# A change to a kernel

A Trainium2 kernel in Tile. Each change is traced through the code before it is run; then its result is given, and at the end why.

## The inputs

From the reference program:

~~~python
D_MODEL = 1024
BATCH = 1
SEQ = 256
DEPTH = 2
D_MLSTM = D_MODEL
N_MLSTM_HEADS = 4
MLSTM_HEAD_DIM = D_MLSTM // N_MLSTM_HEADS
D_CONV = D_MODEL
N_CONV_GROUPS = 8
D_MIX = D_MLSTM + D_CONV
D_IN_PROJ = 2 * D_MLSTM + 2 * D_CONV
MLSTM_CONV_K = 4
CONFORMER_CONV_K = 31
CHUNK = 128
D_FF = 4 * D_MODEL
N_ADA = 6
EPS = 1e-6
DEPTH_2 = 1
MEM_LEN = 256
RMS_EPS = 1e-6
NEG_INF = -1e30
FORCE = 1e6
POOL_WINDOWS = (2, 4, 8, 16)
POOL_GROUPS = len(POOL_WINDOWS)
POOL_GROUP_DIM = D_MODEL // 8
POOL_WIDTH = POOL_GROUPS * POOL_GROUP_DIM
NSA_HEADS = 16
NSA_KV_HEADS = 4
NSA_GROUP = NSA_HEADS // NSA_KV_HEADS
HEAD_DIM = 64
NSA_WIDTH = NSA_HEADS * HEAD_DIM
KV_WIDTH = NSA_KV_HEADS * HEAD_DIM
CMP_LEN = 32
CMP_STRIDE = 16
SEL_BLOCK = 64
N_SELECT = 16
WINDOW = 512
NSA_Q_BLOCK = 64
X_HEADS = 4
X_HEAD_DIM = 128
X_WIDTH = X_HEADS * X_HEAD_DIM
N_BUCKETS = 32
MAX_DISTANCE = 128
PEER_HEADS = 8
N_KEYS = 128
N_EXPERTS = N_KEYS * N_KEYS
PEER_QDIM = 256
PEER_HALF = PEER_QDIM // 2
def setup_inputs(seed=0):
    out = dict(first_inputs(seed))
    for name, value in second_inputs(seed + 1).items():
        if name != "x":
            out[name + "_2"] = value
    return out
def setup_inputs(seed=0):
    import zlib
    import numpy as np
    out = dict(_drawn_inputs(seed))
    spreads = {}
    factors = {'b_conv_m': 5.224,
     'g_mh': 3.716,
     'b_dw': 3.966,
     'g_cn': 2.967,
     'b_cn': 8.0,
     'pe_k_2': 64.0,
     'g_mem_2': 8.0,
     'g_ffn_2': 5.874,
     'rel_bias_2': 3.061,
     'pool_scale_2': 3.895}
    for name, (base, spread) in spreads.items():
        noise = np.random.default_rng([zlib.crc32(name.encode()), seed]).standard_normal(out[name].shape)
        drawn = base * np.exp(spread * noise) if base else spread * noise
        out[name] = __import__('jax').numpy.asarray(drawn.astype(out[name].dtype))
    for name, factor in factors.items():
        out[name] = (out[name] * factor).astype(out[name].dtype)
    return out
~~~

## The kernel

This version passes the check below. Parts that the changes do not touch are left out, as marked.

~~~python
import math
from contextlib import ExitStack
import concourse.bass as bass
import concourse.tile as tile
from concourse import mybir
from concourse._compat import with_exitstack
F32 = mybir.dt.float32
F32R = mybir.dt.float32r
U32 = mybir.dt.uint32
AF = mybir.ActivationFunctionType
OP = mybir.AluOpType
PSUM = bass.MemoryType.PSUM
P = 128
T = 256
D = 1024
KC = 8
L1 = 2
N_B = 101
STORE = 72
EPS = 1e-6
COLS = {}
NCOL = 0
for _l in range(L1):
    for _n, _w in (("b_ada", 48), ("g_pre_mix", 8), ("g_post_mix", 8), ("g_pre_mlp", 8), ("g_post_mlp", 8),
                   ("b_conv_m", 8), ("g_mh", 8), ("b_dw", 8), ("g_cn", 8), ("b_cn", 8),
                   ("w_conv_m", 32), ("w_dw", 256), ("b_gi", 1), ("b_gf", 1)):
        COLS[_n, _l] = (NCOL, _w)
        NCOL += _w
for _n, _w in (("c", 8), ("g_mix_2", 8), ("pool_scale_2", 4), ("g_mem_2", 8), ("g_ffn_2", 8), ("g_final_2", 8)):
    COLS[_n] = (NCOL, _w)
    NCOL += _w
CONST = {}
NCONST = 0
for _n, _w in (("ident", 128), ("sel_i", 128), ("sel_f", 128), ("sel_b", 512), ("diag", 32), ("has", 1), ("rcnt", 64)):
    CONST[_n] = (NCONST, _w)
    NCONST += _w
class Stream:
    RAW, HI, LO = 4, 4, 3
    def __init__(self, nc, pool):
        self.nc, self.pool = nc, pool
        self.units = []
        self.n_dma = self.n_hi = self.n_lo = self.n_use = 0
        self.raw, self.hi, self.lo = {}, {}, {}
        self.sub = nc.vector
    def add(self, ap):
        self.units.append(ap)
    def pump(self):
        nc, n = self.nc, len(self.units)
        while True:
            moved = False
            while self.n_dma < n and self.n_dma < self.n_lo + self.RAW:
                t = self.pool.tile([P, KC, P], F32, name="wraw", tag="wraw", bufs=self.RAW)
                nc.sync.dma_start(t, self.units[self.n_dma])
                self.raw[self.n_dma] = t
                self.n_dma += 1
                moved = True
            i = self.n_hi
            if i < self.n_dma and i < self.n_use + self.HI:
                self.hi[i] = self.pool.tile([P, KC, P], F32R, name="whi", tag="whi", bufs=self.HI)
                nc.scalar.copy(self.hi[i], self.raw[i])
                self.n_hi += 1
                moved = True
            i = self.n_lo
            if i < self.n_hi and i < self.n_use + self.LO:
                self.lo[i] = self.pool.tile([P, KC, P], F32R, name="wlo", tag="wlo", bufs=self.LO)
                self.sub.tensor_tensor(out=self.lo[i], in0=self.raw.pop(i), in1=self.hi[i].bitcast(F32),
                                       op=OP.subtract)
                self.n_lo += 1
                moved = True
            if not moved:
                break
    def next(self):
        self.pump()
        i = self.n_use
        assert i < self.n_lo
        self.n_use += 1
        return self.hi.pop(i), self.lo.pop(i)
@with_exitstack
def build(ctx: ExitStack, tc: tile.TileContext, A, out, stop=None):
    nc = tc.nc
    ctx.enter_context(tc.manual_schedule())
    ADA = 3.0
    const = ctx.enter_context(tc.tile_pool(name="const", bufs=1))
    wp = ctx.enter_context(tc.tile_pool(name="wp", bufs=1))
    act = ctx.enter_context(tc.tile_pool(name="act", bufs=11))
    sm = ctx.enter_context(tc.tile_pool(name="sm", bufs=2))
    ps = ctx.enter_context(tc.tile_pool(name="ps", bufs=1, space=PSUM))
    dram = ctx.enter_context(tc.tile_pool(name="dram", bufs=1, space=bass.MemoryType.DRAM))
    b1_stack = ExitStack()
    b1 = b1_stack.enter_context(tc.tile_pool(name="b1", bufs=1))
    def big(name, shape=(P, KC, T), dt=F32):
        return act.tile(list(shape), dt, name=name, tag="act")
    def small(name, n=T, bufs=2):
        return sm.tile([P, n], F32, name=name, tag=name, bufs=bufs)
    def mm_bank():
        return ps.tile([P, 512], F32, name="mm", tag="mm", bufs=2)
    def aux_bank():
        return ps.tile([P, 512], F32, name="aux", tag="aux", bufs=2)
    def acc_bank():
        return ps.tile([P, 512], F32, name="acc", tag="acc", bufs=4)
    mm = nc.tensor.matmul
    sc = nc.scalar
    ve = nc.vector
    cols = const.tile([P, NCOL], F32, name="cols")
    nc.sync.dma_start(cols, A["cols"])
    def col(name, l=None, i=0, n=1):
        o, w = COLS[(name, l)] if l is not None else COLS[name]
        return cols[:, o + i:o + i + n]
    x = const.tile([P, KC, T], F32, name="x")
    nc.sync.dma_start(x, A["xT"])
    cst = const.tile([P, NCONST], F32, name="cst")
    nc.sync.dma_start(cst, A["cst"])
    def cc(name, i=0, n=None):
        o, w = CONST[name]
        return cst[:, o + i:o + i + (n or w)]
    ident = cc("ident")
    eps = const.tile([P, 1], F32, name="eps")
    nc.gpsimd.memset(eps, EPS)
    ones = {}
    for d in (1, 128, 256):
        ones[d] = const.tile([P, P], F32, name=f"ones{d}")
        nc.gpsimd.memset(ones[d], 1.0 / d)
    table = [None]
    def tab(name):
        if table[0] != name:
            sc.preload_act_table_set(name)
            table[0] = name
    LNEXP, SILU, EXP = "natural_log_exp_and_others", "silu_and_others", "exp_and_others"
    pending = []
    def flush():
        while pending:
            pending.pop(0)()
    def split_chunk(src, hi, lo):
        sc.copy(hi, src)
        pending.append(lambda: ve.tensor_tensor(out=lo, in0=src, in1=hi.bitcast(F32), op=OP.subtract))
    later = []
    def run_later():
        while later:
            later.pop(0)()
    bgq, fillq = [], []
    credit = [0.0]
    def bg(budget):
        credit[0] += budget
        while bgq and credit[0] > 0:
            try:
                credit[0] -= next(bgq[0]) or 1.0
            except StopIteration:
                bgq.pop(0)
        if not bgq:
            credit[0] = 0.0
    def fill(n):
        while n > 0 and fillq:
            try:
                next(fillq[0])
                n -= 1
            except StopIteration:
                fillq.pop(0)
    def finish(g):
        for _ in g:
            pass
    ws = Stream(nc, wp)
    def three(o, hi, lo, rhs, start, stop):
        xh, xl = rhs
        mm(o, hi, xh, start=start, stop=False)
        mm(o, hi, xl, start=False, stop=False)
        mm(o, lo, xh, start=False, stop=stop)
    def unit(rhs, o, start, stop):
        flush()
        hi, lo = ws.next()
        for k in range(KC):
            three(o, hi[:, k, :], lo[:, k, :], rhs[k], start and k == 0, stop and k == KC - 1)
            if k == 3:
                run_later()
    def unit_pair(rhs, outs):
        flush()
        w = [ws.next() for _ in outs]
        for k in range(KC):
            for o, (hi, lo) in zip(outs, w):
                three(o, hi[:, k, :], lo[:, k, :], rhs[k], k == 0, k == KC - 1)
            if k == 3:
                run_later()
    def pairs(hi, lo):
        return [(hi[:, k, :], lo[:, k, :]) for k in range(KC)]
    def sum_acc(o, sq, k):
        mm(o[:, :T], ones[1], sq, start=k == 0, stop=k == KC - 1)
    def rstd_of(o):
        r = small("rs_r")
        tab(LNEXP)
        sc.activation(r, o[:, :T], AF.Ln, bias=eps, scale=1.0 / D)
        sc.activation(r, r, AF.Exp, scale=-0.5)
        return r
    def sumsq(src):
        o = aux_bank()
        for k in range(KC):
            q = small("sq", bufs=2)
            sc.activation(q, src[:, k, :], AF.Square)
            sum_acc(o, q, k)
        return o
# ... lines 199 to 213 left out
    def premod(l, g, isc):
        s = b1.tile([P, KC], F32, name="premod", tag="premod", bufs=2)
        ve.scalar_tensor_tensor(out=s, in0=mods[l][:, isc * 8:isc * 8 + 8], scalar=1.0, in1=col(g, l, n=8),
                                op0=OP.add, op1=OP.mult)
        return s
    def gated(l, g, igt):
        s = b1.tile([P, KC], F32, name="gated", tag="gated", bufs=2)
        ve.tensor_tensor(out=s, in0=mods[l][:, igt * 8:igt * 8 + 8], in1=col(g, l, n=8), op=OP.mult)
        return s
    def evict_y(o, y, k, gcol, so):
        q = small("sq", bufs=2)
        sc.activation(q, o, AF.Square)
        sc.activation(y[:, k, :], o, AF.Identity, scale=gcol[:, k:k + 1])
        later.append(lambda: sum_acc(so, q, k))
    def residual(y, so):
        run_later()
        r = rstd_of(so)
        fill(2)
        o = aux_bank()
        for k in range(KC):
            t = small("ta", bufs=3)
# ... lines 235 to 243 left out
    csil = const.tile([P, KC], F32, name="csil")
    sc.activation(csil, col("c", n=8), AF.Silu)
    crep = const.tile([P, KC, 32], F32, name="crep")
    ve.tensor_copy(crep, csil[:, :, None].to_broadcast([P, KC, 32]))
    mods = [const.tile([P, 48], F32, name=f"mod{l}") for l in range(L1)]
    def ada(l, part, bank, ahead, eng):
        wt = {}
        def load(n):
            if n < 4:
                wt[n] = big("wada", (P, 2, D))
                eng.dma_start(wt[n], A["w_ada"][l, 2 * n * P:2 * (n + 1) * P, part * D:(part + 1) * D].rearrange(
                    "(a p) d -> p a d", a=2))
        for n in range(ahead):
            load(n)
        yield ADA
        o = bank()
        for n in range(4):
            w = wt.pop(n)
            for a in range(2):
                for g in range(4):
                    mm(o[32 * g:32 * g + 32, 0:T], crep[:, 2 * n + a, :], w[:, a, g * T:(g + 1) * T],
                       start=n == 0 and a == 0, stop=n == 3 and a == 1, tile_position=(0, 32 * g))
            load(n + ahead)
            yield ADA
        row = b1.tile([P, 512], F32, name="wide", tag="wide", bufs=3)
        sc.copy(row[:, 0:T], o[:, 0:T])
        yield 1.0
        tr = bank()
        for b in range(2):
            nc.tensor.transpose(tr[:, b * P:(b + 1) * P], row[:, b * P:(b + 1) * P], ident)
        m = mods[l][:, part * 8:(part + 1) * 8]
        src = tr[:, 0:T].rearrange("p (b g r) -> p g b r", b=2, g=4)[:, :, :, 0]
        ve.tensor_tensor(out=m.rearrange("p (g b) -> p g b", b=2), in0=src,
                         in1=col("b_ada", l, part * 8, 8).rearrange("p (g b) -> p g b", b=2), op=OP.add)
        yield 1.0
    rvd = dram.tile([16, 384], F32, name="rvd")
    def bias_rows():
        relx = b1.tile([33, 16], F32, name="relx")
        nc.gpsimd.memset(relx[32:33, :], -1e30)
        nc.sync.dma_start(relx[0:32, :], A["rel"])
        oh = b1.tile([P, 512], F32, name="wide", tag="wide", bufs=3)[0:33, 0:384]
        nc.sync.dma_start(oh, A["buckets"])
        o = aux_bank()
        mm(o[0:16, 0:384], relx, oh, start=True, stop=True)
        rv = b1.tile([P, 512], F32, name="wide", tag="wide", bufs=3)[0:16, 0:384]
        ve.tensor_copy(rv, o[0:16, 0:384])
        nc.gpsimd.dma_start(rvd, rv)
    memo = {}
    def memory_prep():
        mt = big("mem")
        nc.gpsimd.dma_start(mt, A["memT"])
        yield
        o = aux_bank()
        for k in range(KC):
            q = small("sq", bufs=2)
# ... lines 299 to 310 left out
            split_chunk(t, hi[:, k, :], lo[:, k, :])
            if k % 2:
                yield
        memo["h"] = pairs(hi, lo)
        memo["kv"] = big("mkv", (P, 2, 4, T))
        yield
    def memory_keys():
        for c in range(4):
            o = mm_bank()
            hi, lo = ws.next()
            for k in range(KC):
                three(o[:, :T], hi[:, k, :], lo[:, k, :], memo["h"][k], k == 0, k == KC - 1)
                if k % 2:
                    yield
            sc.copy(memo["kv"][:, 0, c, :], o[:, :T])
    def memory_values():
        outs = [mm_bank(), mm_bank()]
        for _ in token_major(memo["h"], outs, 4, 512):
            yield
        for s in range(2):
            sc.copy(memo["kv"][:, 1, 2 * s:2 * s + 2, :].rearrange("p a b -> p (a b)"), outs[s])
    def token_major(rhs, outs, n_units, n):
        per = 1024 // n
        for u in range(n_units):
            hi, lo = ws.next()
            h2 = hi.rearrange("p a b -> p (a b)")
            l2 = lo.rearrange("p a b -> p (a b)")
            for s in range(2):
                for i in range(per):
                    k = u * per + i
                    xh, xl = rhs[k][0][:, s * P:(s + 1) * P], rhs[k][1][:, s * P:(s + 1) * P]
                    wh, wl = h2[:, i * n:(i + 1) * n], l2[:, i * n:(i + 1) * n]
                    o = outs[s][:, 0:n]
                    mm(o, xh, wh, start=k == 0, stop=False)
                    mm(o, xh, wl, start=False, stop=False)
                    mm(o, xl, wh, start=False, stop=k == KC - 1)
                    if n == 512 or i % 2:
                        yield
    if stop is None or stop < 2:
        for l in range(L1 if stop is None else stop + 1):
            for u in range(54):
                ws.add(A["wA"][l, u])
            if l == 1 and stop is None:
                for u in range(4):
                    ws.add(A["wB"][u])
            for u in range(54, 118):
                ws.add(A["wA"][l, u])
    if stop is None or stop >= 2:
        for u in range(4 if stop is None else 0, N_B):
            ws.add(A["wB"][u])
        for j in range(STORE):
            ws.add(A["pu"][j])
        for j in range(P):
            if j + STORE < P:
                ws.add(A["pu"][j + STORE])
            ws.add(A["pv"][:, j, :].rearrange("i (c d) -> i c d", c=KC))
    apad = [b1.tile([P, 288], F32, name=f"apad{i}") for i in range(2)]
    xpad = [b1.tile([P, 3 + T], F32, name=f"xpad{i}") for i in range(3)]
    for t in apad + xpad:
        nc.gpsimd.memset(t, 0.0)
    cvd = [dram.tile([D, 288], F32, name=f"cvd{l}") for l in range(L1)]
    def layer(l, xo):
        h = modulated(x, xo, premod(l, "g_pre_mix", 1), mods[l][:, 0:8], l == 0)
        tab(SILU)
        wg = b1.tile([P, 24, 32], F32, name="wg", tag="wg", bufs=1)
        nc.gpsimd.dma_start(wg, A["wg"][l])
        if l == 0:
            bgq.extend(ada(0, n, acc_bank, 2, nc.gpsimd) for n in (2, 3, 4))
        else:
            bgq.extend(ada(1, n, acc_bank, 2, nc.gpsimd) for n in (2, 3, 4, 5))
        win = {}
        def conv_load(c):
            if c >= KC:
                return
            r = b1.tile([P, 4, 284], F32, name="cwin", tag="cwin", bufs=2)
            src = cvd[l][:, :]
            for j in range(4):
                nc.sync.dma_start(r[32 * j:32 * j + 32],
                                    bass.AP(tensor=src.tensor, offset=src.offset + c * P * 288 + j,
                                            ap=[[288, 32], [32 * 288, 4], [1, 284]]))
            t = b1.tile([P, 32, 32], F32, name="ctap", tag="ctap", bufs=2)
            nc.gpsimd.tensor_tensor(out=t, in0=col("w_dw", l, c * 32, 32)[:, :, None].to_broadcast([P, 32, 32]),
                                    in1=cc("diag")[:, None, :].to_broadcast([P, 32, 32]), op=OP.mult)
            win[c] = (r, t)
        def conv31(c):
            o = aux_bank()
            r, t = win.pop(c)
            for k in range(8):
                for g in range(4):
                    mm(o[32 * g:32 * g + 32, 0:T], t[:, g * 8 + k, :], r[:, g, 4 * k:4 * k + T], start=k == 0,
                       stop=k == 7, tile_position=(0, 32 * g))
                if k % 2:
                    yield
            conv_load(c + 2)
            sc.activation(cv[:, c, :], o[:, 0:T], AF.Identity, bias=col("b_dw", l, c), scale=0.5)
        def conv_norm(c2):
            mu = aux_bank()
            cp2 = cv[:, 2 * c2:2 * c2 + 2, :].rearrange("p a b -> p (a b)")
            mm(mu, ones[128], cp2, start=True, stop=True)
            ve.tensor_tensor(out=cp2, in0=cp2, in1=mu, op=OP.subtract)
            sq = b1.tile([P, 512], F32, name="wide", tag="wide", bufs=3)
            sc.activation(sq, cp2, AF.Square)
            yield
            mm(mu, ones[128], sq, start=True, stop=True)
            s2 = b1.tile([P, 512], F32, name="wide", tag="wide", bufs=3)
            tab(LNEXP)
            sc.activation(s2, mu, AF.Ln, bias=eps)
            sc.activation(s2, s2, AF.Exp, scale=-0.5)
            ve.tensor_tensor(out=cp2, in0=cp2, in1=s2, op=OP.mult)
            yield
        for c in range(KC):
            ob, oa = mm_bank(), mm_bank()
            if c == 0:
                unit_pair(h, [ob[:, :T], oa[:, :T]])
            else:
                unit(h, ob[:, :T], True, True)
            sg = small("sg")
            sc.activation(sg, ob[:, :T], AF.Tanh, scale=0.5)
            bg(1)
            if c:
                unit(h, oa[:, :T], True, True)
            ap = apad[c % 2]
            ve.scalar_tensor_tensor(out=ap[:, 30:286], in0=sg, scalar=1.0, in1=oa[:, :T], op0=OP.add, op1=OP.mult)
            nc.gpsimd.dma_start(cvd[l][c * P:(c + 1) * P, :], ap)
            bg(1)
        conv_load(0)
        conv_load(1)
        xms = {}
        xmh, xml = big("xm_h", dt=F32R), big("xm_l", dt=F32R)
        xch, xcl = big("xc_h", dt=F32R), big("xc_l", dt=F32R)
        def conv4(c):
            t = small("ta", bufs=3)
            xm = xms.pop(c)
            sc.activation(t, xm[:, 0:T], AF.Identity, scale=col("w_conv_m", l, c * 4), bias=col("b_conv_m", l, c))
            for k in range(1, 4):
                ve.scalar_tensor_tensor(out=t, in0=xm[:, k:k + T], scalar=col("w_conv_m", l, c * 4 + k), in1=t,
                                        op0=OP.mult, op1=OP.add)
            xc = small("tb", bufs=3)
            sc.activation(xc, t, AF.Silu)
            split_chunk(xc, xch[:, c, :], xcl[:, c, :])
        sz = big("sz")
        hg = b1.tile([P, KC], F32, name="hg", tag="hg", bufs=2)
        ve.tensor_scalar(hg, col("g_mh", l, n=8), 0.5, None, op0=OP.mult)
        for c in range(KC):
            o = mm_bank()
            unit(h, o[:, :T], True, True)
            xm = xms[c] = xpad[c % 3]
            sc.copy(xm[:, 3:], o[:, :T])
            split_chunk(xm[:, 3:], xmh[:, c, :], xml[:, c, :])
            if c:
                conv4(c - 1)
            bg(1)
            o = mm_bank()
            unit(h, o[:, :T], True, True)
            sc.activation(sz[:, c, :], o[:, :T], AF.Tanh, scale=0.5)
            sc.activation(sz[:, c, :], sz[:, c, :], AF.Identity, scale=hg[:, c:c + 1], bias=hg[:, c:c + 1])
            bg(1)
        conv4(KC - 1)
        bg(1000)
        cv = big("cv")
        for c in range(KC):
            bgq.append(conv31(c))
            if c % 2:
                bgq.append(conv_norm(c // 2))
        flush()
        v = big("v", (P, 2, 4, 256))
        vsum = b1.tile([P, 2, 4], F32, name="vsum", tag="vsum", bufs=1)
        for hp in range(2):
            hi, lo = ws.next()
            for j in range(2):
                hd = 2 * hp + j
                for s in range(2):
                    o = mm_bank()
                    for k in range(2):
                        xh = xmh[:, hd * 2 + k, s * P:(s + 1) * P]
                        xl = xml[:, hd * 2 + k, s * P:(s + 1) * P]
                        wi = (j * 2 + k) * 2
                        wh = hi[:, wi:wi + 2, :].rearrange("p a b -> p (a b)")
                        wl = lo[:, wi:wi + 2, :].rearrange("p a b -> p (a b)")
                        mm(o[:, :T], xh, wh, start=k == 0, stop=False)
                        mm(o[:, :T], xh, wl, start=False, stop=False)
                        mm(o[:, :T], xl, wh, start=False, stop=k == 1)
                    sc.activation(v[:, s, hd, :], o[:, :T], AF.Copy, accum_out=vsum[:, s, hd:hd + 1])
        vT = big("vT")
        def transpose_v(c2):
            o = aux_bank()
            for j in range(2):
                c = 2 * c2 + j
                for s in range(2):
                    nc.tensor.transpose(o[:, j * T + s * P:j * T + (s + 1) * P],
                                        v[:, s, c // 2, (c % 2) * P:(c % 2 + 1) * P], ident)
            ve.tensor_copy(vT[:, 2 * c2:2 * c2 + 2, :].rearrange("p a b -> p (a b)"), o)
        q, kk = big("q"), big("k")
        n = 0
        for dst in (q, kk):
            for hp in range(2):
                hi, lo = ws.next()
                for j in range(2):
                    hd = 2 * hp + j
                    for m in range(2):
                        o = mm_bank()
                        for k in range(2):
                            wi = (j * 2 + k) * 2 + m
                            three(o[:, :T], hi[:, wi, :], lo[:, wi, :],
                                  (xch[:, hd * 2 + k, :], xcl[:, hd * 2 + k, :]), k == 0, k == 1)
                        sc.copy(dst[:, hd * 2 + m, :], o[:, :T])
                transpose_v(n)
                n += 1
        go = aux_bank()
        for i in (4, 5, 2, 3, 0, 1):
            for g in range(4):
                n = i * 4 + g
                src = (q, kk, vT)[n // 8][:, n % 8, :]
                mm(go[32 * g:32 * g + 32, :T], wg[:, n, :], src, start=i == 4, stop=i == 1,
                   tile_position=(0, 32 * g))
        rows = big("rows")
        gsb = rows[:, 0, :]
        ve.tensor_copy(gsb, go[:, :T])
        bg(1)
        gp = aux_bank()
        mm(gp[:, 0:T], cc("sel_f"), gsb, start=True, stop=True)
        mm(gp[:, T:], cc("sel_i"), gsb, start=True, stop=True)
        fg, ig, ft = rows[:, 1, :], rows[:, 2, :], rows[:, 3, :]
        bcum, rr, mx, emt = rows[:, 4, :], rows[:, 5, :], rows[:, 6, :], rows[:, 7, :]
        tab(LNEXP)
        sc.activation(ft, gp[:, 0:T], AF.Abs, bias=col("b_gf", l))
        sc.activation(ft, ft, AF.Exp, scale=-1.0)
        sc.activation(ft, ft, AF.Ln, bias=1.0)
        ve.tensor_scalar(fg, gp[:, 0:T], col("b_gf", l), 0.0, op0=OP.add, op1=OP.min)
        ve.tensor_scalar(ig, gp[:, T:], col("b_gi", l), None, op0=OP.add)
        ss = []
        def scores(hd):
            so = acc_bank()
            ss.append(so)
            for k in range(2):
                kc = hd * 2 + k
                mm(so[:, 0:T], kk[:, kc, 0:P], q[:, kc, :], start=k == 0, stop=k == 1)
            for k in range(2):
                kc = hd * 2 + k
                mm(so[:, T:384], kk[:, kc, P:], q[:, kc, P:], start=k == 0, stop=k == 1)
# ... lines 551 to 556 left out
        bg(2)
        rT = aux_bank()
        for s in range(2):
            nc.tensor.transpose(rT[:, s * P:(s + 1) * P], rr[:, s * P:(s + 1) * P], ident)
        ve.tensor_tensor_scan(mx, one_row, rr, 0.0, op0=OP.mult, op1=OP.max)
        negm = b1.tile([P, 512], F32, name="wide", tag="wide", bufs=3)[:, 0:384]
        ve.tensor_scalar(negm[:, 0:T], mx, -1.0, None, op0=OP.mult)
        ve.tensor_scalar(negm[:, T:], mx[:, P:], -1.0, None, op0=OP.mult)
        rc = b1.tile([P, 2, 4], F32, name="rc", tag="rc", bufs=1)
        ve.tensor_copy(rc, rT[:, 0:T].rearrange("p (s h r) -> p s h r", s=2, h=4)[:, :, :, 0])
        ve.tensor_tensor(out=emt, in0=bcum, in1=mx, op=OP.add)
        nv = b1.tile([P, 2, 4], F32, name="nv", tag="nv", bufs=1)
# ... lines 569 to 571 left out
        def weights(hd):
            wb = mm_bank()
            mm(wb[:, 0:384], cc("sel_b", hd * P, P), negm, start=True, stop=True)
            w = b1.tile([P, 384], F32, name="mw", tag="mw", bufs=2)
            tab(LNEXP)
            sc.activation(w[:, 0:T], wb[:, 0:T], AF.Exp, bias=rc[:, 0, hd:hd + 1])
            sc.activation(w[:, T:], wb[:, T:384], AF.Exp, bias=rc[:, 1, hd:hd + 1])
            for o in (0, T):
                nc.gpsimd.affine_select(w[:, o:o + P], w[:, o:o + P], pattern=[[1, P]], compare_op=OP.is_ge,
                                        fill=0.0, base=0, channel_multiplier=-1)
            wts.append(w)
        weights(0)
        sc.activation(emt, emt, AF.Exp, scale=-1.0)
        den = aux_bank()
        nsb = big("nsb")
        for hd in range(4):
            for s in range(2):
                ve.tensor_scalar(v[:, s, hd, :], v[:, s, hd, :], nv[:, s, hd:hd + 1], None, op0=OP.add)
            sw = b1.tile([P, 384], F32, name="msw", tag="msw", bufs=2)
# ... lines 591 to 594 left out
            bg(1)
            no = acc_bank()
            for e in range(2):
                mm(no[:, e * T:(e + 1) * T], v[:, 0, hd, e * P:(e + 1) * P], sw[:, 0:T], start=True, stop=False)
                mm(no[:, e * T + P:(e + 1) * T], v[:, 1, hd, e * P:(e + 1) * P], sw[:, T:], start=False, stop=True)
            mm(den[32 * hd:32 * hd + 32, 0:T], ones[1][:, 0:32], sw[:, 0:T], start=True, stop=False,
               tile_position=(0, 32 * hd))
            mm(den[32 * hd:32 * hd + 32, P:T], ones[1][:, 0:32], sw[:, T:], start=False, stop=True,
               tile_position=(0, 32 * hd))
            sq = b1.tile([P, 512], F32, name="wide", tag="wide", bufs=3)
            sc.activation(sq, no, AF.Square)
            ve.tensor_tensor(out=nsb[:, 2 * hd:2 * hd + 2, :], in0=no.rearrange("p (a b) -> p a b", a=2),
                             in1=sz[:, 2 * hd:2 * hd + 2, :], op=OP.mult)
            for e in range(2):
                mm(den[32 * hd:32 * hd + 32, T:], ones[256][:, 0:32], sq[:, e * T:(e + 1) * T], start=e == 0,
                   stop=e == 1, tile_position=(0, 32 * hd))
        dd, vv = rows[:, 0, :], rows[:, 1, :]
        sc.activation(dd, den[:, 0:T], AF.Abs)
        ve.tensor_tensor(out=dd, in0=dd, in1=emt, op=OP.max)
        ve.scalar_tensor_tensor(out=dd, in0=dd, scalar=EPS, in1=dd, op0=OP.mult, op1=OP.mult)
        ve.tensor_tensor(out=vv, in0=den[:, T:], in1=dd, op=OP.add)
        ve.tensor_scalar(vv, vv, 1e18, None, op0=OP.min)
        tab(LNEXP)
        sc.activation(vv, vv, AF.Ln)
        sc.activation(vv, vv, AF.Exp, scale=-0.5)
        bg(4)
        hmh, hml = big("hm_h", dt=F32R), big("hm_l", dt=F32R)
        for hd in range(4):
            o = acc_bank()
            mm(o[:, 0:T], cc("sel_b", hd * P, P), vv, start=True, stop=True)
            for e in range(2):
                c = hd * 2 + e
                ve.tensor_tensor(out=nsb[:, c, :], in0=nsb[:, c, :], in1=o[:, 0:T], op=OP.mult)
                flush()
                split_chunk(nsb[:, c, :], hmh[:, c, :], hml[:, c, :])
            bg(1)
        bg(10000)
        ah, al = big("a_h", dt=F32R), big("a_l", dt=F32R)
        hm = pairs(hmh, hml)
        accs = [acc_bank() for _ in range(4)]
        yo = [accs[m // 2][:, (m % 2) * T:(m % 2 + 1) * T] for m in range(KC)]
        tab(SILU)
        if l == 1 and stop is None:
            bgq.append(memory_prep())
        for m in range(KC):
            unit(hm, yo[m], m % 2 == 0, False)
            sc.activation(cv[:, m, :], cv[:, m, :], AF.Silu, bias=col("b_cn", l, m), scale=col("g_cn", l, m))
            split_chunk(cv[:, m, :], ah[:, m, :], al[:, m, :])
            bg(1)
        if l == 0:
            fillq.append(ada(0, 5, mm_bank, 4, nc.gpsimd))
            fill(1)
        elif stop is None:
            fillq.append(memory_keys())
        gc = gated(l, "g_post_mix", 2)
        y = big("y")
        so = aux_bank()
        for m in range(KC):
            unit(pairs(ah, al), yo[m], False, m % 2 == 1)
            bg(1)
            if m % 2:
                evict_y(yo[m - 1], y, m - 1, gc, so)
                evict_y(yo[m], y, m, gc, so)
        bg(1000)
        xo = residual(y, so)
        h = modulated(x, xo, premod(l, "g_pre_mlp", 4), mods[l][:, 24:32])
        fill(1000)
        accs = [acc_bank() for _ in range(4)]
        yo = [accs[m // 2][:, (m % 2) * T:(m % 2 + 1) * T] for m in range(KC)]
        gc = gated(l, "g_post_mlp", 5)
        so = None
        if l == 0 and stop is None:
            bgq.append(ada(1, 0, aux_bank, 2, nc.gpsimd))
        def square(c, o, fh, fl):
            r = small("ta", bufs=3)
            sc.activation(r, o, AF.Relu)
            f = small("tb", bufs=3)
            sc.activation(f, r, AF.Square)
            split_chunk(f, fh[:, c, :], fl[:, c, :])
        for kg in range(4):
            fh, fl = big("f_h", dt=F32R), big("f_l", dt=F32R)
            for c in range(KC):
                if kg == 0 and c < 2:
                    if c == 0:
                        o2 = [mm_bank()[:, :T] for _ in range(2)]
                        unit_pair(h, o2)
                    square(c, o2[c], fh, fl)
                    continue
                o = mm_bank()
                unit(h, o[:, :T], True, True)
                square(c, o[:, :T], fh, fl)
                bg(1)
            if kg == 3:
                y = big("y")
                so = aux_bank()
                if l == 0:
                    fillq.append(ada(1, 1, mm_bank, 4, nc.gpsimd))
                    fill(1)
                elif stop is None:
                    fillq.append(memory_values())
            for m in range(KC):
                unit(pairs(fh, fl), yo[m], kg == 0 and m % 2 == 0, kg == 3 and m % 2 == 1)
                if kg == 3 and m % 2:
                    evict_y(yo[m - 1], y, m - 1, gc, so)
                    evict_y(yo[m], y, m, gc, so)
        return residual(y, so)
    bias_rows()
    if stop is None or stop < 2:
        parts = [ada(0, n, mm_bank, 4, nc.sync) for n in (1, 0)]
        for g in parts:
            next(g)
        xo = sumsq(x)
        for g in parts:
            finish(g)
        for l in range(L1):
            xo = layer(l, xo)
            fill(1000)
            if stop == l:
                break
    else:
        xo = sumsq(x)
    b1_stack.close()
    if stop is not None and stop < 2:
        nc.sync.dma_start(out, x)
        return
    if stop is not None:
        finish(memory_prep())
        flush()
        finish(memory_keys())
        finish(memory_values())
    wk_stack = ctx.enter_context(ExitStack())
    wk = wk_stack.enter_context(tc.tile_pool(name="wk", bufs=1))
    wcmp = big("wcmp", (P, 2, 16, 64))
    nc.sync.dma_start(wcmp, A["wcmp"])
    pe = wk.tile([P, 2, 16], F32, name="pe")
    nc.sync.dma_start(pe, A["pe"])
    wgrp = wk.tile([P, 4, P], F32, name="wgrp")
    nc.sync.dma_start(wgrp, A["wgrp"])
    src = rvd[:, :]
    tzs = []
    for g2 in range(2):
        tz = big("tz", (P, KC, T))
        nc.sync.dma_start(tz, bass.AP(tensor=src.tensor, offset=src.offset + g2 * 8 * 384,
                                      ap=[[1, P], [384, 8], [1, T]]))
        tzs.append(tz)
    kcz = wk.tile([P, 4, 32], F32, name="kcz")
    nc.gpsimd.memset(kcz, 0.0)
    vcx = wk.tile([P, 2, 4, 32], F32, name="vcx")
    nc.gpsimd.memset(vcx, 0.0)
    vcr = wk.tile([P, 4, 4, 64], F32, name="vcr")
    nc.gpsimd.memset(vcr, 0.0)
    tcm = wk.tile([P, 2, 16, 32], F32, name="tcm")
    nc.gpsimd.memset(tcm, -1e30)
    up = wk.tile([P, 16 + T], F32, name="up")
    nc.gpsimd.memset(up[:, 0:16], 0.0)
    mkv = memo["kv"]
    h = modulated(x, xo, col("g_mix_2", n=8), None)
    tab(EXP)
    kz = big("kz", (P, 4, 512))
    nc.gpsimd.memset(kz, 0.0)
    def tokens(i, outs):
        tok = wk.tile([P, 4, T], F32, name="tok", tag="st", bufs=2)
        for c in range(2):
            for hf in range(2):
                r = slice(64 * hf, 64 * hf + 64)
                sc.copy(tok[0:64, 2 * c + hf, :], outs[c][r, :T])
                ve.tensor_copy(tok[64:128, 2 * c + hf, 0:T - 1], outs[c][r, 1:T])
        blk = wk.tile([P, 16, 4, 15], F32, name="blk", tag="pt", bufs=2)
        for l2 in range(0, 16, 8):
            ve.tensor_tensor(out=blk[:, l2:l2 + 8],
# ... lines 765 to 767 left out
    def compress(i, blk):
        o = aux_bank()
        for l in range(16):
            for hf in range(2):
# ... lines 772 to 780 left out
    def spread_vc():
        tr = aux_bank()
        for gp in range(2):
            nc.tensor.transpose(tr[:, gp * P:(gp + 1) * P], vcx[:, gp].rearrange("p a b -> p (a b)"), ident)
        for r in range(4):
            b = slice(32 * r, 32 * r + 32)
            ve.tensor_copy(vcr[b, r].rearrange("p a b -> p (a b)"), tr[b, 0:T])
# ... lines 788 to 795 left out
    bgs = wk.tile([P, 2, 3, 16], F32, name="bgs")
# ... lines 797 to 800 left out
    def spread_gates():
        tr = aux_bank()
        for t in range(2):
            nc.tensor.transpose(tr[:, t * P:(t + 1) * P], bgT[:, t * P:(t + 1) * P], ident)
        ve.tensor_scalar(bgs.rearrange("p t b h -> p t (b h)"),
                         tr[:, 0:T].rearrange("p (t n) -> p t n", t=2)[:, :, 0:48], 1.0, 0.5, op0=OP.add,
                         op1=OP.mult)
        ve.tensor_scalar(bgs[:, 0, 0, :], bgs[:, 0, 0, :], cc("has"), None, op0=OP.mult)
# ... lines 809 to 822 left out
    pct = wk.tile([P, 4, T], F32, name="pct")
    def cmp_steps(g):
        gp = g // 2
        o = aux_bank()
        for r in range(4):
            mm(o[32 * r:32 * r + 32, 0:T], kcz[:, g, :], q[:, gp * 4 + r, :], start=True, stop=True,
# ... lines 829 to 831 left out
        yield
        tr = aux_bank()
        for t in range(2):
            nc.tensor.transpose(tr[:, t * P:(t + 1) * P], s[:, t * P:(t + 1) * P], ident)
        p = wk.tile([P, 2, 4, 32], F32, name="pc", tag="pc", bufs=2)
# ... lines 837 to 839 left out
        m = wk.tile([P, 2, 4], F32, name="cm", tag="cm", bufs=2)
# ... lines 841 to 849 left out
        yield
        tr = aux_bank()
        for t in range(2):
            nc.tensor.transpose(tr[:, t * P:(t + 1) * P], p[:, t].rearrange("p r c -> p (r c)"), ident)
        sc.copy(pct[:, g, :], tr[:, 0:T])
        yield
    def cmp_all():
        gens = [cmp_steps(g) for g in range(4)]
        for n in range(7):
            for g in range(3, -1, -1):
                if 0 <= n - g < 4:
                    next(gens[g])
            yield
    bgq.append(cmp_all())
    for c in range(4):
        o = mm_bank()
# ... lines 866 to 878 left out
    def cross():
# ... lines 880 to 883 left out
        def c1(t, h2):
            if h2 == 0:
                ps_[t] = (wk.tile([P, 4, T], F32, name="xp", tag="st", bufs=2),
                          wk.tile([P, 4], F32, name="xm4", tag="xm4", bufs=2),
                          wk.tile([P, 4], F32, name="xf4", tag="xf4", bufs=2))
            p, m, f = ps_[t]
            o = acc_bank()
            for j in range(2):
                hd = 2 * h2 + j
# ... lines 893 to 900 left out
        def c2(t):
            p, m, f = ps_[t]
            ve.reciprocal(f, f)
            for hd in range(4):
                ve.tensor_scalar(p[:, hd, :], p[:, hd, :], f[:, hd:hd + 1], None, op0=OP.mult)
        def c3(t, h2):
            p = ps_[t][0]
            tr = aux_bank()
            for j in range(2):
                for mb in range(2):
                    nc.tensor.transpose(tr[:, (j * 2 + mb) * P:(j * 2 + mb + 1) * P],
                                        p[:, 2 * h2 + j, mb * P:(mb + 1) * P], ident)
            sc.copy(pt[:, 2 * h2:2 * h2 + 2, :, t * P:(t + 1) * P].rearrange("p a b t -> p (a b) t"),
                    tr.rearrange("p (a t) -> p a t", a=4))
        def c4(hd):
            o = aux_bank()
            for mb in range(2):
                vv = mkv[:, 1].rearrange("p a b -> p (a b)")[:, mb * 512 + hd * P:mb * 512 + (hd + 1) * P]
                mm(o[:, 0:T], vv, pt[:, hd, mb, :], start=mb == 0, stop=mb == 1)
            split_chunk(o[:, 0:T], xo2[0][:, 0, hd, :], xo2[0][:, 1, hd, :])
# ... lines 921 to 936 left out
        for hd in range(0, 4, 2):
            c4(hd)
            c4(hd + 1)
            yield
    bgq.append(cross())
    vt = wk.tile([P, 2, 2, T], F32, name="vt")
    for br in range(2):
# ... lines 944 to 950 left out
    def att_scores(u):
# ... lines 952 to 954 left out
        st = wk.tile([P, 2, 2, ns], F32, name="st", tag="st", bufs=2)
        for i in range(2):
            hd = g * 4 + rp * 2 + i
            o = acc_bank()
            rhs = kz[:, g, :].rearrange("p (b s) -> p b s", b=2)[:, :, 0:ns]
            mm(o[:, 0:2 * ns], q[:, gp * 4 + rp * 2 + i, tch * P:(tch + 1) * P], rhs, start=True, stop=True)
# ... lines 961 to 964 left out
        m = wk.tile([P, 2, 2], F32, name="sm4", tag="sm4", bufs=3)
        m4 = m.rearrange("p i b -> p (i b)")
        ve.tensor_reduce(m4, s4, axis=mybir.AxisListType.X, op=OP.max, negate=True)
        f = wk.tile([P, 2, 2], F32, name="sf4", tag="sf4", bufs=3)
# ... lines 969 to 972 left out
    def att_scale(u, st, f):
        g, tch, rp = u
        s4 = st.rearrange("p i b s -> p (i b) s")
        f4 = f.rearrange("p i b -> p (i b)")
        ve.reciprocal(f4, f4)
        hd = g * 4 + rp * 2
        ve.tensor_tensor(out=f, in0=f, in1=bgs[:, tch, 1:3, hd:hd + 2].rearrange("p b h -> p h b"), op=OP.mult)
        for n in range(4):
            ve.tensor_scalar(s4[:, n, :], s4[:, n, :], f4[:, n:n + 1], None, op0=OP.mult)
    def att_transpose(u, st):
        g, tch, rp = u
        nb = 2 if tch else 1
        pt = wk.tile([P, 2 * nb, 2, P], F32, name="pt", tag="pt", bufs=2)
        for b2 in range(nb):
            tr = aux_bank()
            for j in range(2):
                br, sb = (b2, j) if nb == 2 else (j, 0)
# ... lines 990 to 995 left out
    def att_values(u, pt):
# ... lines 997 to 999 left out
        r = slice(64 * hf, 64 * hf + 64)
        o = acc_bank()
        for n in range(2 * nb):
            br, sb = (n // 2, n % 2) if nb == 2 else (n, 0)
# ... lines 1004 to 1011 left out
    def attention():
        onhl.extend((big("on_h", dt=F32R), big("on_l", dt=F32R)))
        us = [(g, tch, rp) for g in range(4) for rp in range(2) for tch in (1, 0)]
        n = len(us)
# ... lines 1016 to 1029 left out
    def pool_mix(g, pl):
        o = mm_bank()
        mm(o[:, :T], wgrp[:, g, :], pl, start=True, stop=True)
        t = small("tb", bufs=3)
        sc.activation(t, o[:, :T], AF.Copy, scale=col("pool_scale_2", i=g))
        split_chunk(t, plh[:, g, :], pll[:, g, :])
    for g in range(4):
# ... lines 1037 to 1042 left out
        while d < w:
            b = small("pa", 16 + T, bufs=2)
            ve.tensor_tensor(out=b[:, d:], in0=a[:, d:], in1=a[:, 0:16 + T - d], op=OP.add)
            nc.gpsimd.memset(b[:, 0:d], 0.0)
            a = b
            d *= 2
# ... lines 1049 to 1053 left out
        later.append(lambda g=g, pl=pl: pool_mix(g, pl))
        bg(2)
    bg(1000)
    bgq.append(attention())
    mg = big("mg")
    def merge(br, c, y):
# ... lines 1060 to 1074 left out
    def y_half(rh, rl, key):
        def f(o, c):
            if c % 2 == 0:
                half[key] = ws.next()
            hi, lo = half[key]
            for k in range(4):
                n = (c % 2) * 4 + k
                three(o, hi[:, n, :], lo[:, n, :], (rh[:, k, :], rl[:, k, :]), k == 0, k == 3)
        return f
# ... lines 1084 to 1092 left out
    for c in range(KC):
        merge(1, c, lambda o, c: unit(on, o, True, True))
        split_chunk(mg[:, c, :], mgh[:, c, :], mgl[:, c, :])
    xo = aux_bank()
    def project(c, o):
        ve.scalar_tensor_tensor(out=x[:, c, :], in0=o[:, :T], scalar=0.5, in1=x[:, c, :], op0=OP.mult, op1=OP.add)
        sq = small("sq", bufs=2)
        sc.activation(sq, x[:, c, :], AF.Square)
        later.append(lambda: sum_acc(xo, sq, c))
# ... lines 1102 to 1116 left out
    pp = ctx.enter_context(tc.tile_pool(name="pp", bufs=1))
# ... lines 1118 to 1120 left out
    iota = pp.tile([P, P], F32, name="iota")
    nc.gpsimd.iota(iota, pattern=[[1, P]], base=0, channel_multiplier=0, allow_small_or_imprecise_dtypes=True)
    sv = pp.tile([P, 2, 16, 16], F32, name="sv")
    iu = pp.tile([P, 2, 16, 16], U32, name="iu")
    icol, jcol, gcol = [pp.tile([P, T], F32, name=n) for n in ("icol", "jcol", "gcol")]
    def top16(src, val, idx):
        w = pp.tile([P, T], F32, name="tk", tag="tk", bufs=2)[:, 0:src.shape[-1]]
        ve.max(val[:, 0:8], src)
        ve.max_index(idx[:, 0:8], val[:, 0:8], src)
        ve.match_replace(w, val[:, 0:8], src, -3e38)
        ve.max(val[:, 8:16], w)
        ve.max_index(idx[:, 8:16], val[:, 8:16], w)
    def keys(grp, t, bank):
        for i in range(4):
            hp = grp * 4 + i
            top16(bank[:, i * P:(i + 1) * P], sv[:, t, hp, :], iu[:, t, hp, :])
            yield 1.7
    def route(t):
        X = mybir.AxisListType.X
        fi = pp.tile([P, 16, 16], F32, name="fi", tag="fi", bufs=1)
        ve.tensor_copy(fi, iu[:, t])
        cand = pp.tile([P, 8, 16, 16], F32, name="cand", tag="st8", bufs=2)
# ... lines 1143 to 1146 left out
        best = pp.tile([P, 8, 16], F32, name="best", tag="best", bufs=1)
        pos = pp.tile([P, 2, 8, 16], U32, name="pos", tag="pos", bufs=1)
# ... lines 1149 to 1154 left out
        pf = pp.tile([P, 2, 8, 16], F32, name="pf", tag="pf", bufs=1)
        ve.tensor_copy(pf, pos)
        top = pp.tile([P, 8], F32, name="top", tag="top", bufs=1)
# ... lines 1158 to 1160 left out
        sm8 = pp.tile([P, 8], F32, name="sm8", tag="sm8", bufs=1)
# ... lines 1162 to 1166 left out
        for s in range(2):
            eq = pp.tile([P, 8, 16, 16], F32, name="eq", tag="st8", bufs=2)
# ... lines 1169 to 1177 left out
            yield 2.4
        tr = aux_bank()
        for n, d in enumerate(dst):
            nc.tensor.transpose(tr[:, n * P:(n + 1) * P], d, ident)
# ... lines 1182 to 1184 left out
    NB = 4
    KBUD, UBUD, WCOST = 2.6, 2.6, 1.2
    wd = dram.tile([16, P, P * 16], F32, name="wd")
    def onehots(b):
        oa = pp.tile([P, NB, P], F32, name="oa", tag="oa", bufs=2)
        ob = pp.tile([P, NB, P], F32, name="ob", tag="ob", bufs=2)
        for i in range(NB):
            t = b * NB + i
            ve.tensor_scalar(oa[:, i, :], iota, icol[:, t:t + 1], None, op0=OP.is_equal)
            ve.tensor_scalar(ob[:, i, :], iota, jcol[:, t:t + 1], gcol[:, t:t + 1], op0=OP.is_equal, op1=OP.mult)
        return oa, ob
    wts = {}
    def load_w(jb):
        w = pp.tile([P, 16, 8, 16], F32, name="wt", tag="st8", bufs=2)
        nc.sync.dma_start(w.rearrange("p g j t -> p g (j t)"),
                          wd[:, :, jb * 128:(jb + 1) * 128].rearrange("g p n -> p g n"))
        wts[jb] = w
    def weights():
        nxt = onehots(0)
        stg = None
        for b in range(T // NB):
            oa, ob = nxt
            if b + 1 < T // NB:
                nxt = onehots(b + 1)
            o = aux_bank()
            for i in range(NB):
                mm(o[:, i * P:(i + 1) * P], oa[:, i, :], ob[:, i, :], start=True, stop=True)
            if b % 4 == 0:
                stg = pp.tile([P, P, 16], F32, name="stg", tag="st8", bufs=2)
# ... lines 1214 to 1217 left out
        load_w(0)
    ws.sub = nc.gpsimd
    gens = []
    for grp in range(4):
        while any(g.gi_frame is not None for g in gens[:max(0, 2 * grp - 2)]):
            bg(1)
        banks = [acc_bank(), acc_bank()]
        for i in range(4):
            hp = grp * 4 + i
# ... lines 1227 to 1230 left out
            def score(i=i, hp=hp, qc=qc, banks=banks):
                for t in range(2):
                    mm(banks[t][:, i * P:(i + 1) * P], qc[:, t * P:(t + 1) * P], sk[:, hp, :], start=True, stop=True)
            later.append(score)
            bg(KBUD)
        def select(grp=grp, banks=banks):
            for t in range(2):
                g = keys(grp, t, banks[t])
                gens.append(g)
                bgq.append(g)
        later.append(select)
    later.append(lambda: bgq.extend([route(0), route(1), weights()]))
    store = [big(f"store{i}") for i in range(STORE // 8)]
    def slot(j):
        j %= STORE
        return store[j // 8][:, j % 8, :]
    def u_unit(j):
        o = mm_bank()
        unit(h, o[:, :T], True, True)
        return o
# ... lines 1251 to 1256 left out
    def weighted(j):
        if j % 8 == 0 and j // 8 + 1 < 16:
            load_w(j // 8 + 1)
        w = wts[j // 8][:, :, j % 8, :]
        g = small("ta", bufs=3)
        ve.tensor_tensor(out=g.rearrange("p (a b) -> p a b", a=16), in0=slot(j).rearrange("p (a b) -> p a b", a=16),
                         in1=w, op=OP.mult)
        return g
    def split(g):
        gh = pp.tile([P, T], F32R, name="gh", tag="gh", bufs=2)
        gl = pp.tile([P, T], F32R, name="gl", tag="gl", bufs=2)
        split_chunk(g, gh, gl)
        flush()
        return gh, gl
    accs = [acc_bank() for _ in range(4)]
    yo = [accs[m // 2][:, (m % 2) * T:(m % 2 + 1) * T] for m in range(KC)]
    nxt = split(weighted(0))
    for j in range(P):
# ... lines 1275 to 1282 left out
        for c in range(KC):
            mm(yo[c], hi[:, c, :], gh, start=j == 0 and c % 2 == 0, stop=False)
            mm(yo[c], lo[:, c, :], gh, start=False, stop=False)
            mm(yo[c], hi[:, c, :], gl, start=False, stop=j == P - 1 and c % 2 == 1)
    xo = aux_bank()
    for c in range(KC):
        ve.tensor_tensor(out=x[:, c, :], in0=x[:, c, :], in1=yo[c], op=OP.add)
# ... lines 1290 to 1298 left out
def layout(inp):
    import numpy as np
    f = {k: np.asarray(v) for k, v in inp.items()}
    def colmat(v, w):
        return v.reshape(w, P).T
    def actT(v):
        return v.reshape(T, KC, P).transpose(2, 1, 0)
    cols = np.zeros((P, NCOL), np.float32)
    def put(name, l, a):
        o, w = COLS[(name, l)] if l is not None else COLS[name]
        cols[:, o:o + w] = a
    for l in range(L1):
        put("b_ada", l, colmat(f["b_ada"][l], 48))
        for n in ("g_pre_mix", "g_post_mix", "g_pre_mlp", "g_post_mlp", "b_conv_m", "g_mh", "b_dw", "g_cn", "b_cn"):
            put(n, l, colmat(f[n][l], 8))
        put("w_conv_m", l, f["w_conv_m"][l].reshape(4, 8, P).transpose(2, 1, 0).reshape(P, 32))
# ... lines 1315 to 1325 left out
    def putc(name, a):
        o, w = CONST[name]
        cst[:, o:o + w] = a
# ... lines 1329 to 1335 left out
    def tiles(w):
        K, M = w.shape
        return w.reshape(K // P, P, M // P, P).transpose(2, 1, 0, 3)
# ... lines 1339 to 1364 left out
    def kvc(i):
        return w2[:, o_kv + 256 * i:o_kv + 256 * (i + 1)]
    def rows(w, n):
        return w.reshape(w.shape[0] * n // 1024 // P, 1024 // n, P, n).transpose(0, 2, 1, 3).reshape(-1, P, KC, P)
    def halves(w):
        t = tiles(w)
        return t.reshape(4, 2, P, 4, P).transpose(0, 2, 1, 3, 4).reshape(4, P, KC, P)
# ... lines 1372 to 1407 left out
def kernel(**inputs):
# ... lines 1409 to 1413 left out
    aps = {n: nc.dram_tensor(n, a.shape, mybir.dt.from_np(a.dtype), kind="ExternalInput").ap()
           for n, a in arrays.items()}
    out = nc.dram_tensor("out", (P, KC, T), F32, kind="ExternalOutput").ap()
# ... lines 1417 to 1421 left out
~~~

## The check

Each version is built for the chip and then run in the instruction-level simulator with its race detector on. The run must end, and the outputs must be finite and agree with the reference within bounds. A version can fail by a data race, a semaphore race, a deadlock, NaN or inf, wrong values, a read of memory that it has not written, or a refusal by the build. The simulator fills memory that was never written with NaN and refuses most reads of bytes that still belong to an earlier tile. Tile gives a tile its slot at its first write; tiles of one tag take their slots in the order in which the code first writes them, while other ready work may be reordered; a deadlock over slots is found when the kernel is built. The race detector takes semaphore waits and drains, with what follows from them, as order. Queue order serves between TensorE's matmuls and transposes, except in the row-tile case below; on another engine it does not order a compute instruction's write after an earlier compute instruction's read, whatever the distance. It also counts as data races, when nothing orders them, two engines on one PSUM bank and 32-partition quadrant, reads included; two matmuls from different row tiles of one tiling mode into one bank and quadrant; and two Pool instructions in which different Q7 cores both read or both write the same 16 partitions, the cores being counted from each operand's start partition. A wait on an engine's compute instruction covers its earlier compute instructions. Most reads of SBUF or PSUM bytes last written under another tensor's name are refused, padding included.

## Change 1, to the kernel above

~~~diff
--- before.py
+++ after.py
@@ -79,7 +79,7 @@
 def build(ctx: ExitStack, tc: tile.TileContext, A, out, stop=None):
     nc = tc.nc
     ctx.enter_context(tc.manual_schedule())
-    ADA = 3.0
+    ADA = 2.8
     const = ctx.enter_context(tc.tile_pool(name="const", bufs=1))
     wp = ctx.enter_context(tc.tile_pool(name="wp", bufs=1))
     act = ctx.enter_context(tc.tile_pool(name="act", bufs=11))
@@ -375,9 +375,9 @@
         wg = b1.tile([P, 24, 32], F32, name="wg", tag="wg", bufs=1)
         nc.gpsimd.dma_start(wg, A["wg"][l])
         if l == 0:
-            bgq.extend(ada(0, n, acc_bank, 2, nc.gpsimd) for n in (2, 3, 4))
+            bgq.extend(ada(0, n, acc_bank, 2, nc.gpsimd) for n in (2, 3))
         else:
-            bgq.extend(ada(1, n, acc_bank, 2, nc.gpsimd) for n in (2, 3, 4, 5))
+            bgq.append(ada(1, 4, acc_bank, 2, nc.gpsimd))
         win = {}
         def conv_load(c):
             if c >= KC:
@@ -438,13 +438,15 @@
         xms = {}
         xmh, xml = big("xm_h", dt=F32R), big("xm_l", dt=F32R)
         xch, xcl = big("xc_h", dt=F32R), big("xc_l", dt=F32R)
-        def conv4(c):
+        def taps(c):
             t = small("ta", bufs=3)
             xm = xms.pop(c)
             sc.activation(t, xm[:, 0:T], AF.Identity, scale=col("w_conv_m", l, c * 4), bias=col("b_conv_m", l, c))
             for k in range(1, 4):
                 ve.scalar_tensor_tensor(out=t, in0=xm[:, k:k + T], scalar=col("w_conv_m", l, c * 4 + k), in1=t,
                                         op0=OP.mult, op1=OP.add)
+            return t
+        def conv4(c, t):
             xc = small("tb", bufs=3)
             sc.activation(xc, t, AF.Silu)
             split_chunk(xc, xch[:, c, :], xcl[:, c, :])
@@ -457,21 +459,23 @@
             xm = xms[c] = xpad[c % 3]
             sc.copy(xm[:, 3:], o[:, :T])
             split_chunk(xm[:, 3:], xmh[:, c, :], xml[:, c, :])
+            bg(1)
             if c:
-                conv4(c - 1)
-            bg(1)
+                conv4(c - 1, t)
             o = mm_bank()
             unit(h, o[:, :T], True, True)
             sc.activation(sz[:, c, :], o[:, :T], AF.Tanh, scale=0.5)
             sc.activation(sz[:, c, :], sz[:, c, :], AF.Identity, scale=hg[:, c:c + 1], bias=hg[:, c:c + 1])
+            t = taps(c)
             bg(1)
-        conv4(KC - 1)
-        bg(1000)
+        conv4(KC - 1, t)
         cv = big("cv")
         for c in range(KC):
             bgq.append(conv31(c))
             if c % 2:
                 bgq.append(conv_norm(c // 2))
+        if l == 0:
+            bgq.append(ada(0, 4, acc_bank, 2, nc.gpsimd))
         flush()
         v = big("v", (P, 2, 4, 256))
         vsum = b1.tile([P, 2, 4], F32, name="vsum", tag="vsum", bufs=1)
@@ -664,7 +668,9 @@
         gc = gated(l, "g_post_mlp", 5)
         so = None
         if l == 0 and stop is None:
-            bgq.append(ada(1, 0, aux_bank, 2, nc.gpsimd))
+            bgq.extend(ada(1, n, aux_bank, 2, nc.gpsimd) for n in (0, 2, 3))
+        elif l == 1:
+            bgq.append(ada(1, 5, aux_bank, 2, nc.gpsimd))
         def square(c, o, fh, fl):
             r = small("ta", bufs=3)
             sc.activation(r, o, AF.Relu)
~~~

### Trace

**Step 1. Hunks in order.**
- `ADA = 2.8`: the cost each heavy `ada` step yields to `bg`. It touches no memory, only the point where steps are issued.
- Start of `layer`: layer 0 queues parts 2, 3 (part 4 dropped here). Layer 1 queues only part 4 (parts 2, 3, 5 dropped here). Touches `acc` banks, `wada` tiles of tag `act`, and `mods[l]`.
- `conv4` is split into `taps(c)`, which returns `t` (tag `ta`, 3 buffers), and `conv4(c, t)`. Touches `xpad`, `xms`, `xch`, `xcl`.
- Second projection loop: `bg(1)` now precedes `conv4(c - 1, t)`, `taps(c)` follows the `sz` work, and `bg(1000)` is gone.
- After the convolution generators, layer 0 queues `ada(0, 4, acc_bank, ...)`.
- MLP: layer 0 queues `ada(1, n, aux_bank, ...)` for n = 0, 2, 3. Layer 1 queues `ada(1, 5, aux_bank, ...)`.

**Step 2. Cost arithmetic.** One `ada` yields `ADA` five times (once after the loads, four times in the loop) and 1.0 twice, so 14 + 2 = 16 units. In layer 0, parts 2 and 3 cost 32. The two projection loops give 8 × 2 + 8 × 2 = 32 calls of `bg(1)`. The float 2.8 lies slightly below 2.8, so credit stays a hair positive at whole totals and the next step still issues. Both parts therefore have all their work issued by the end of the second loop, and removing `bg(1000)` leaves at most an exhausted generator in the queue.

**Step 3. Are layer 0's parts written before they are read?** Part 2 is read by `gated(l, "g_post_mix", 2)`, and part 3 by `mods[l][:, 24:32]` in the later `modulated`; both follow step 2. Part 4 is read by `premod(l, "g_pre_mlp", 4)`. Its generator sits behind eight `conv31` and four `conv_norm`, and `bg(10000)` drains it before the `accs = [acc_bank() ...]` of the mixing stage. Part 5 comes from `fillq.append(ada(0, 5, ...))`, drained by `fill(1000)` before `gated(l, "g_post_mlp", 5)`. Layer 0 is in order.

**Step 4. The split convolution.** For c = 0, `xm = xms[0] = xpad[0]` is filled by `sc.copy`, there is no `conv4`, and `taps(0)` pops it and makes `t`. For c = 1, `xpad[1]` is filled, `conv4(0, t)` consumes the previous `t`, then `taps(1)` makes a new one. For c = 4, `xpad[1]` is refilled three trips after `taps(1)` read it, and Tile orders that write after the earlier reads. For c = 7, `taps(7)` is followed by `conv4(KC - 1, t)`. Every chunk 0..7 is processed once. At most one `ta` tile is carried over a trip, against three slots. The lambda in `split_chunk` keeps its own `xc`, and `flush()` precedes the next unit or the `v` products. This hunk holds.

**Step 5. Layer 0's MLP queue.** Three generators cost 48. Calls of `bg(1)`: kg 0 gives 6 (c = 2..7), and kg 1, 2, 3 give 8 each, so 30. Part 0 finishes at 16. Part 2 has spent 16 + 14 = 30 after its matmuls, and by the float remainder its row copy also issues at call 30. Part 3 is not started. Does an `aux` bank stay held while `so = aux_bank()` and the bank in `residual` are wanted? The row copy `sc.copy(row[:, 0:T], o[:, 0:T])` is already issued, so part 2's bank can be released. `residual` is partly left out, so nothing further is claimed about its banks.

**Step 6. What layer 1 needs on entry.** Its first `modulated` uses parts 1 and 0. Part 0 finished in step 5; part 1 is in `fillq` and drained by `fill(1000)` at the latest. The remnants of parts 2 and 3 are still in `bgq`, and part 4 is appended behind them. The total is 48 + 16 = 64 units. By the end of the second loop 30 + 32 = 62 calls have been made, which reaches part 4's row copy (assuming the omitted functions call no `bg`). The `bg(1)` after `gsb` then issues its transposes and its add, before the definition of `scores`. So part 4's `acc` banks do not meet the four score banks on this count. Parts 2, 3 and 4 are written before `gated(l, "g_post_mix", 2)` and `premod(l, "g_pre_mlp", 4)`, since `bg(10000)` drains anything left.

**Step 7. Who writes part 5 of layer 1?** The old writer was the list `(2, 3, 4, 5)` at the layer's start, drained by `bg(1000)`. The only remaining one is `bgq.append(ada(1, 5, aux_bank, 2, nc.gpsimd))`. The order in the MLP section is `gc = gated(l, "g_post_mlp", 5)`, then `so = None`, then the `if`/`elif` that appends this generator. Can the read be deferred? `gated` is a plain function. On call it issues `ve.tensor_tensor(out=s, in0=mods[l][:, igt * 8:igt * 8 + 8], ...)`, reading `mods[1][:, 40:48]`. A generator body starts only at its first `next`, so the part-5 add into `m = mods[l][:, part * 8:(part + 1) * 8]` comes later in code order.

Could anything else have filled columns 40..47? `mods` is made by `const.tile([P, 48], ...)` with no printed memset, and the other parts write 0..39. The printed lines show no other writer. Tile follows the order in which the code accesses a tile, so it orders the later add after this read and cannot supply the value to it. The read meets bytes never written.

**Step 8. Consequence.** The simulator's fill there is NaN. The product `s` is `gc`, which `evict_y` uses as the scale of `y`, so unwritten bytes would also poison `y` and then `x` through `residual`. The read itself comes first. It does not depend on schedule, because no write precedes it.

**Step 9. Remaining place.** `ada(1, 5)` then runs in layer 1's MLP with 30 calls against 16 units, so it finishes before `so` is allocated. Its two `wada` tiles are live beside `h`, `fh` and `fl`, which fits 11 slots unless omitted lines hold many more.

**Step 10. Weighing.** The regrouped queues and the split convolution close on the printed lines. A slot stall through omitted lines is only possible. The read of `mods[1][:, 40:48]` ahead of its sole writer is certain on every schedule. The forecast is a failure by a read of never-written memory, with NaN downstream as its nearest alternative label.

Verdict before the run: it reads memory that it has not written, or goes out of bounds (chance of passing: 3 in 100).

### Result

The version read memory that it had not written, or went out of bounds.

~~~text
RuntimeError: Attempt to read data for sbuf tensor mod1_97 (id: 16) accessed memory that's uninitialized
~~~

## Trying a fix

Step 7 found it. The message's `mod1_97` is the `mods[1]` tile named `mod1`, whose columns 40 to 47 `gated(l, "g_post_mlp", 5)` reads before `ada(1, 5)` runs. Only `evict_y` at `kg == 3` needs `gc`, so the read can move there.

~~~diff
--- before.py
+++ after.py
@@ -666,5 +666,4 @@
         accs = [acc_bank() for _ in range(4)]
         yo = [accs[m // 2][:, (m % 2) * T:(m % 2 + 1) * T] for m in range(KC)]
-        gc = gated(l, "g_post_mlp", 5)
         so = None
         if l == 0 and stop is None:
@@ -692,4 +691,5 @@
                 bg(1)
             if kg == 3:
+                gc = gated(l, "g_post_mlp", 5)
                 y = big("y")
                 so = aux_bank()
~~~

Before the moved line, layer 1 makes 6 + 8 + 8 + 8 = 30 calls of `bg(1)` against 16 units for part 5, so its add precedes the read. Layer 0's part 5 is already complete there. The `act` tiles counted on printed lines stay at about nine of 11. The remaining risk is a fault from the regrouped queues later in the run, which the first fault may have hidden. Chance of passing: 86 in 100.

The patched version passed the check.

The run confirms that the patched version passes the whole check; it was not run on a chip. The patch cures the fault and keeps every line of the change, giving up only the early `gated` call, in both layers. The order rests on 30 calls against 16 units, with no drain before the read. The nine `act` tiles rest partly on the left-out lines of `modulated`. The regrouped hunks were not tested alone.

## Why change 1 failed

Tile orders conflicting accesses to one tile as the code issues them, and a generator issues nothing until `next`. A read called before the writer's first `next` therefore stays ahead of it. This follows from the code; the refusal comes from the message.

Before the change, the early queueing of part 5 and its drain by `bg(1000)` protected the read. A chip would be harmed too (not run): the code would scale `y` by whatever bytes stood there.

The trace in hindsight. Step 7 decided it and holds.

Recounted: an `ada` costs 16; 32 calls against 32 units in layer 0; 30 MLP calls; 62 calls by the end of layer 1's second loop, against 64 units. The float remainder in steps 5 and 6 is real, since ten times the stored 2.8 falls just below 28.

Steps 5, 6 and 9 rested partly on left-out lines (`residual`, `modulated`, the slots held). The failing run settles the uninitialized read and, since a deadlock over slots is found when the kernel is built, that there was none. That the patched version passed with the split convolution and the regrouped queues kept supports steps 2 to 4. It also bears out the count in step 9, on which the moved read relies. The trace named no second fault, and none showed.

To carry over. When a change moves a generator that fills part of a tile to a later queue, find each reader of any of those columns and check that a drain of that queue, or a recounted number of steps that completes the generator, stands between the new append and the reader's call.
